# A change to a kernel

A Trainium2 kernel in Tile. Each change is traced through the code before it is run; then its result is given, and at the end why.

## The inputs

From the reference program:

~~~python
D_MODEL = 1024
BATCH = 1
SEQ = 128
DEPTH = 1
DEC_BATCH = 1
DEC_SEQ = 1024
PAST_LEN = 128
GRID_W = 64
N_HEADS_A = 8
DK_A = 64
DV_A = 2 * DK_A
E_A = N_HEADS_A * DV_A
N_HEADS_R = 8
DK_R = 64
DV_R = 2 * DK_R
E_R = N_HEADS_R * DV_R
CHUNK = 128
Q_BLOCK = 128
ROPE_BASE = 10000.0
QA_W = N_HEADS_A * 2 * DK_A
KA_W = N_HEADS_A * 2 * DK_A
VA_W = E_A
ZA_W = E_A
QR_W = N_HEADS_R * DK_R
KR_W = N_HEADS_R * DK_R
VR_W = E_R
ZR_W = E_R
IN_W = QA_W + KA_W + VA_W + ZA_W + QR_W + KR_W + VR_W + ZR_W
IN_SPLITS = (QA_W, QA_W + KA_W, QA_W + KA_W + VA_W, QA_W + KA_W + VA_W + ZA_W,
             QA_W + KA_W + VA_W + ZA_W + QR_W, QA_W + KA_W + VA_W + ZA_W + QR_W + KR_W,
             QA_W + KA_W + VA_W + ZA_W + QR_W + KR_W + VR_W)
DEEPNORM_ALPHA = (2.0 * DEPTH) ** 0.25
DEEPNORM_BETA = (8.0 * DEPTH) ** -0.25
MOD_EPS = 1e-6
LN_EPS = 1e-5
kernel_name = "diff_retention_adaln_prefix_step"
F32 = jnp.float32
_first_inputs = setup_inputs
~~~

The reference program's inputs, by name, type and shape:

~~~text
x_prompt: float32 [1, 128, 1024]
x_sample: float32 [1, 1024, 1024]
cache_attn_k: float32 [1, 1, 128, 8, 128]
cache_attn_v: float32 [1, 1, 128, 8, 128]
state_ret_fwd: float32 [1, 1, 8, 64, 128]
state_ret_bwd: float32 [1, 1, 8, 64, 128]
c: float32 [1, 1024]
c_ctx: float32 [1024]
w_mod: float32 [1, 1024, 3072]
b_mod: float32 [1, 3072]
w_in: float32 [1, 1024, 7168]
lam_params: float32 [1, 4, 64]
subln_g: float32 [1, 128]
ret_decay: float32 [1, 2, 8]
ret_gn_g: float32 [1, 1024]
w_pa: float32 [1, 1024, 1024]
w_pr: float32 [1, 1024, 1024]
w_gate: float32 [1, 1024, 2048]
b_gate: float32 [1, 2048]
w_out: float32 [1, 1024, 1024]
ln_g: float32 [1, 1024]
ln_b: float32 [1, 1024]
~~~

## The kernel

This version passes the check below. Parts that the changes do not touch are left out, as marked.

~~~python
import heapq
import math
from contextlib import ExitStack
import numpy as np
import concourse.bass as bass
import concourse.tile as tile
from concourse import mybir
from concourse._compat import with_exitstack
F32 = mybir.dt.float32
F32R = mybir.dt.float32r
AF = mybir.ActivationFunctionType
ALU = mybir.AluOpType
AX = mybir.AxisListType
PSUM = bass.MemoryType.PSUM
P = 128
D = 1024
KT = D // P
NL = 1024
NT = NL + P
NTILE = NT // P
NH = 8
CW = 384
NC = NT // CW
GRID_W = 64
ROPE_BASE = 10000.0
LAM_INIT = 0.8 - 0.6 * math.exp(-0.3 * 0)
ALPHA = 2.0 ** 0.25
MOD_EPS = 1e-6
LN_EPS = 1e-5
SWAP = [i ^ 1 for i in range(32)]
class Sched:
    LAG = 0.2
    def __init__(self):
        self.t = 0.0
        self.e = {"act": 0.0, "dve": 0.0, "pool": 0.0}
        self.q = []
        self.n = 0
        self.banks = {}
        self.pend = {}
        self.ready = {}
    def op(self, eng, cost, after=None):
        s = max(self.e[eng], self.t + self.LAG if after is None else after)
        self.e[eng] = s + cost
        return self.e[eng] + self.LAG
    def later(self, at, fn, tag=None):
        h = [fn]
        heapq.heappush(self.q, (at, self.n, h))
        self.n += 1
        if tag is not None:
            self.pend.setdefault(tag, []).append(h)
    @staticmethod
    def call(h):
        if h:
            h.pop()()
    def guard(self, tag, bufs):
        h = self.pend.get(tag, [])
        while len(h) >= bufs:
            self.call(h.pop(0))
    def due(self):
        while self.q and self.q[0][0] <= self.t:
            self.call(heapq.heappop(self.q)[2])
    def flush(self):
        while self.q:
            t, _, h = heapq.heappop(self.q)
            if h:
                self.t = max(self.t, t)
                self.call(h)
    def bank(self, tag):
        tok = [None]
        self.banks.setdefault(tag, []).append(tok)
        return tok
    def room(self, tag, bufs):
        h = self.banks.get(tag, [])
        if len(h) < bufs:
            return 0.0
        tok = h[-bufs]
        return lambda: tok[0]
    def spawn(self, gen):
        self.live.insert(0, gen)
    def run(self, streams, until):
        live = self.live = list(streams)
# ... lines 82 to 100 left out
def hybrid_step(ctx: ExitStack, tc: tile.TileContext, I: dict, O: dict):
    nc = tc.nc
    sch = Sched()
    done = {}
    def mm(out, lhsT, rhs, start, stop):
        n = rhs.free_size()
        sch.t += max(n / 2400, 0.107) if lhsT.dtype == F32R else max(n / 600, 0.214)
        nc.tensor.matmul(out, lhsT=lhsT, rhs=rhs, start=start, stop=stop)
    def tpose(out, in_):
        sch.t += 0.107
        nc.tensor.transpose(out, in_, ident)
    def act(out, in_, func=AF.Copy, after=None, **kw):
        nc.scalar.activation(out, in_, func, **kw)
        extra = sum(not isinstance(v, (int, float)) for v in kw.values())
        return sch.op("act", 0.06 + out.free_size() / 1200 + 0.09 * extra, after)
    def v_tt(out, a, b, op, after=None):
        nc.vector.tensor_tensor(out, a, b, op=op)
        return sch.op("dve", 0.07 + out.free_size() / 960, after)
    def v_ts(out, a, s1, s2, op0, op1=None, after=None, fast=False):
        kw = {} if op1 is None else {"op1": op1}
        nc.vector.tensor_scalar(out, a, s1, s2, op0=op0, **kw)
        return sch.op("dve", 0.12 + out.free_size() / (1920 if fast else 960), after)
    def v_stt(out, a, s, b, op0, op1, after=None, **kw):
        nc.vector.scalar_tensor_tensor(out, a, s, b, op0=op0, op1=op1, **kw)
        return sch.op("dve", 0.12 + a.free_size() / 960, after)
    def v_recip(out, a, after=None):
        nc.vector.reciprocal(out, a)
        return sch.op("dve", 0.07 + out.free_size() * 0.00625, after)
    def v_bn(out, a, after=None):
        nc.vector.bn_stats(out, a)
        return sch.op("dve", 0.07 + a.free_size() / 960, after)
    def p_tt(out, a, b, op, after=None):
        nc.gpsimd.tensor_tensor(out, a, b, op=op)
        return sch.op("pool", 0.2 + out.free_size() * (0.17 if op == ALU.pow else 0.00205), after)
    def p_ts(out, a, s1, op0, after=None):
        nc.gpsimd.tensor_scalar(out, a, s1, None, op0=op0)
        return sch.op("pool", 0.2 + out.free_size() * 0.0013, after)
    def hi_of(out, src, after=None):
        return act(out, src, after=after)
    def lo_of(eng, out, src, hi, after=None):
        return (v_tt if eng == "v" else p_tt)(out, src, hi.bitcast(F32), ALU.subtract, after)
    def rstd_of(out, var, eps, after=None):
        f = p_ts(out, var, eps, ALU.add, after)
        return p_tt(out, out, mhalf[:, 0:out.free_size()], ALU.pow, f)
    def dma(out, in_):
        nc.sync.dma_start(out=out, in_=in_)
# ... lines 147 to 157 left out
    const = ctx.enter_context(tc.tile_pool(name="const", bufs=1))
    big = ctx.enter_context(tc.tile_pool(name="big", bufs=1))
    wp = ctx.enter_context(tc.tile_pool(name="wp", bufs=2))
    pz = ctx.enter_context(tc.tile_pool(name="pz", bufs=1))
    PS = {}
    def psum_pool(es, tag, bufs):
        pool = es.enter_context(tc.tile_pool(name="ps_" + tag, bufs=bufs, space=PSUM, reuse_waits="tile"))
        PS[tag] = (pool, bufs)
        sch.banks.pop(tag, None)
    def room(tag):
        return sch.room(tag, PS[tag][1])
    def psum(tag, shape=(P, 512)):
        return PS[tag][0].tile(list(shape), F32, tag=tag, name=tag), sch.bank(tag)
    def room_of(tag):
        r = room(tag)
        return r() if callable(r) else r
    def bank_for_dense():
        dense_tags.append(dense_tags.pop(0))
        return dense_tags[-1]
    def psum_now(tag):
        t, tok = psum(tag)
        tok[0] = 0.0
        return t
# ... lines 181 to 183 left out
    Y = big.tile([P, 2, KT, NT], F32R, name="Y")
    ident = const.tile([P, P], F32, name="ident")
    ones = const.tile([P, 2], F32, name="ones")
    mhalf = const.tile([P, 16], F32, name="mhalf")
    bg = const.tile([P, 16], F32, name="bg")
    bm = const.tile([P, 24], F32, name="bm")
    subg = const.tile([P, 1], F32, name="subg")
    gng = const.tile([P, NH], F32, name="gng")
    nlam = const.tile([P, 1], F32, name="nlam")
    class Job:
        def __init__(self, kind, srcs, rhs, evac, gate=None, pool2=None, pre=None):
            self.kind, self.srcs, self.rhs, self.evac = kind, srcs, rhs, evac
            self.gate, self.pool2, self.pre = gate, pool2, pre
            self.raw, self.hi, self.lo = [], [], []
            self.ready = 0.0
        def load(self):
            for s in self.srcs:
                r = wp.tile([P, 1024], F32, tag="raw", name="raw", bufs=3)
                dma(r, s)
                self.raw.append(r)
        def split(self):
            for i, r in enumerate(self.raw):
                pool = self.pool2 if i else wp
                h = pool.tile([P, 1024], F32R, tag="whi", name="whi")
                l = pool.tile([P, 1024], F32R, tag="wlo", name="wlo")
                f = hi_of(h, r)
                self.ready = lo_of("p", l, r, h, f)
                self.hi.append(h)
                self.lo.append(l)
        def views(self):
            n = KT if self.kind == "W" else 4
            return [[t.rearrange("p (k c) -> p k c", k=n) for t in x] for x in (self.hi, self.lo)]
        def k_step(self, ps, hi, lo, k, cs):
            mm(ps, hi[0][:, k, :], self.rhs()[:, 0, k, cs], k == 0, False)
            mm(ps, hi[0][:, k, :], self.rhs()[:, 1, k, cs], False, False)
            mm(ps, lo[0][:, k, :], self.rhs()[:, 0, k, cs], False, k == KT - 1)
        def run(self):
# ... lines 221 to 236 left out
            else:
                for i in range(NTILE):
                    ts = slice(i * P, (i + 1) * P)
                    tag = bank_for_dense()
                    yield lambda: room_of(tag)
                    ps, tok = psum(tag)
                    for k in range(KT):
                        h, l = hi[k // 4][:, k % 4, :], lo[k // 4][:, k % 4, :]
                        r = self.rhs()
                        mm(ps[:, :256], r[:, 0, k, ts], h, k == 0, False)
                        mm(ps[:, :256], r[:, 0, k, ts], l, False, False)
                        mm(ps[:, :256], r[:, 1, k, ts], h, False, k == KT - 1)
                        if k % 4 == 3 and k < KT - 1:
                            yield 0
                    tok[0] = self.evac(i, ps[:, :256])
                    yield 0
    def dense(nxt, mark):
# ... lines 254 to 256 left out
        ahead.load()
        cur.split()
        while cur is not None:
            if ahead is not None:
                ahead.split()
                after = nxt()
                if after is not None:
# ... lines 264 to 269 left out
            cur, ahead = ahead, after
        done[mark] = True
    def y_of():
        return Y
    def phase_h(first):
        es = ExitStack()
        p0 = es.enter_context(tc.tile_pool(name="p0", bufs=1, reuse_waits="tile"))
        with es:
            xnT = p0.tile([P, KT, NT], F32, name="xnT")
            cond = p0.tile([P, KT, 2], F32, name="cond")
            sc = p0.tile([P, KT, 2], F32, name="sc")
            sh = p0.tile([P, KT, 2], F32, name="sh")
            xt = []
            def p0x(name):
                return p0.tile([P, D], F32, tag="xt", name=name, bufs=6)
            def load_x(i):
                t = p0x("xt")
                dma(t, I["x"][i])
                xt.append(t)
            load_x(0)
            dma(ident, I["ident"])
            dma(cond, I["cond"])
            for i in range(1, 6):
                load_x(i)
            nc.gpsimd.memset(ones, 1.0 / P)
            nc.gpsimd.memset(mhalf, -0.5)
            wm = {}
            def load_wm(j):
                for kind, nm in ((1, "w_scale"), (0, "w_shift")):
                    t = p0.tile([P, KT, P], F32, tag="wm", name="wm", bufs=5)
                    dma(t, I[nm][j] if kind else I[nm][j].rearrange("p (k c) -> p k c", c=P))
                    wm[kind, j] = t
            act(sc, cond, AF.Tanh, scale=0.5)
            v_stt(sc, sc, 1.0, cond, ALU.add, ALU.mult)
            v_ts(sc, sc, 0.5, None, ALU.mult)
            nrm = {}
            def stats(i):
                st = p0.tile([P, 2, 6], F32, tag="st", name="st", bufs=2)
                for g in range(2):
                    v_bn(st[:, g, :], xt[i][:, g * 512:(g + 1) * 512])
                mv = p0.tile([P, 2], F32, tag="mv", name="mv", bufs=3)
                nc.vector.bn_aggr(mv, st)
                rs = p0.tile([P, 2], F32, tag="rs", name="rs", bufs=3)
                rstd_of(rs[:, 0:1], mv[:, 1:2], MOD_EPS)
                nrm[i] = (mv, rs)
            scb = []
            stats(0)
            for i in range(NTILE):
                if i + 1 < NTILE:
                    stats(i + 1)
                mv, rs = nrm.pop(i)
                if i % 2:
                    v_stt(rs[:, 1:2], mv[:, 0:1], -1.0, rs[:, 0:1], ALU.mult, ALU.mult)
                    act(xt[i], xt[i], AF.Identity, scale=rs[:, 0:1], bias=rs[:, 1:2])
                else:
                    v_ts(xt[i], xt[i], mv[:, 0:1], rs[:, 0:1], ALU.subtract, ALU.mult, fast=True)
                for g in range(2):
                    tp = psum_now("tp")
                    for k in range(4):
                        kk = g * 4 + k
                        tpose(tp[:, k * P:(k + 1) * P], xt[i][:, kk * P:(kk + 1) * P])
                    act(xnT[:, g * 4:(g + 1) * 4, i * P:(i + 1) * P],
                        tp.rearrange("p (k c) -> p k c", k=4))
                if i + 6 < NTILE:
                    load_x(i + 6)
                if i == 2:
                    dma(bm, I["b_mod"])
                    load_wm(0)
                    first[0].load()
                    load_wm(1)
                    first[1].load()
                if i in (2, 3):
                    t = p0x("scb")
                    dma(t, I["cond_rows"][i - 2].partition_broadcast(P))
                    scb.append(t)
                if i == 5:
                    first[0].split()
                if i == 6:
                    for r in range(2):
                        th = pz.tile([P, NT], F32, tag="o_sb", name="th", bufs=2)
                        act(th[:, :D], scb[r], AF.Tanh, scale=0.5)
                        v_stt(scb[r], th[:, :D], 1.0, scb[r], ALU.add, ALU.mult)
            first[1].split()
            def mod(j):
                ps = psum_now("tp")
                for k in range(KT):
                    mm(ps[:, 0:2], wm[1, j][:, k, :], sc[:, k, :], k == 0, k == KT - 1)
                m1 = p0.tile([P, 2], F32, tag="mod", name="mod", bufs=2)
                w = wm[0, j].rearrange("p k c -> p (k c)")
                for r in range(2):
                    v_stt(p0x("junk"), w, 0.5, scb[r], ALU.mult, ALU.mult, accum_out=sh[:, j, r:r + 1])
                v_ts(m1, ps[:, 0:2], bm[:, 8 + j:9 + j], 1.0, ALU.add, ALU.add)
                v_ts(sh[:, j, :], sh[:, j, :], bm[:, j:j + 1], None, ALU.add)
                if j + 2 < KT:
                    load_wm(j + 2)
                hf = pz.tile([P, NT], F32, tag="o_sb", name="hf", bufs=2)
                for r, (a, b) in enumerate(((0, NL), (NL, NT))):
                    v_ts(hf[:, a:b], xnT[:, j, a:b], m1[:, r:r + 1], sh[:, j, r:r + 1], ALU.mult, ALU.add, fast=True)
                hi_of(Y[:, 0, j, :], hf)
                lo_of("p", Y[:, 1, j, :], hf, Y[:, 0, j, :])
            acc = [[psum_now(("dn", "dx", "a", "a", "a", "a")[3 * n + c]) for c in range(NC)] for n in range(2)]
            vw = [j.views() for j in first]
            mod(0)
            for k in range(KT):
                if k + 1 < KT:
                    mod(k + 1)
                for n, j in enumerate(first):
                    for c in range(NC):
                        j.k_step(acc[n][c][:, :CW], *vw[n], k, slice(c * CW, (c + 1) * CW))
        return acc
    def phase_a():
        es_ps = ExitStack()
        psum_pool(es_ps, "a", 4)
        psum_pool(es_ps, "dx", 1)
        R = {}
        P_A = {}
        def r_job(nm, p):
            def evac(c, ps):
                if c == 0:
                    R[nm, p] = P_A["pa"].tile([P, NT], F32, tag=nm, name=nm)
                f = act(R[nm, p][:, c * CW:(c + 1) * CW], ps)
                if c == NC - 1:
                    done[nm, p] = f
                return f
            return Job("W", [I["w_" + nm][p]], y_of, evac,
                       gate=lambda: 0.0 if p == 0 or ("core", 2 * p - 1) in done else None)
        def load_small():
            dma(bg, I["b_gate"])
            dma(subg, I["subln_g"])
            dma(gng, I["ret_gn_g"])
            p_ts(bg, bg, 0.5, ALU.mult)
            p_ts(subg, subg, (1.0 - LAM_INIT) * 0.25, ALU.mult)
            p_ts(gng, gng, 0.25, ALU.mult)
        first = [r_job("qr", 0), r_job("kr", 0)]
        acc = phase_h(first)
        es = ExitStack()
        pa = es.enter_context(tc.tile_pool(name="pa", bufs=1, reuse_waits="tile"))
        pw2 = es.enter_context(tc.tile_pool(name="pw2", bufs=1, reuse_waits="tile"))
        P_A["pa"] = pa
        for n, j in enumerate(first):
            for c in range(NC):
                j.evac(c, acc[n][c][:, :CW])
        dense_tags.append("dx")
        rc = pa.tile([P, NL], F32, name="rc")
        rsn = pa.tile([P, NL], F32, name="rsn")
        lg = pa.tile([P, 32], F32, name="lg")
        DT = pa.tile([P, NH, P], F32, name="DT")
        RE = pa.tile([P, 2, P], F32, name="RE")
        kdec = pa.tile([P, 16], F32, name="kdec")
        g128 = pa.tile([P, NH], F32, name="g128")
        def decays():
            rd = I["ret_decay"]
            dec = pa.tile([P, 32], F32, name="dec")
# ... lines 423 to 428 left out
            kx = pa.tile([P, 16], F32, name="kx")
            dma(kx, I["ret_kexp"])
            lp = pa.tile([P, 4, 64], F32, name="lp")
            dma(lp, I["lam_params"].partition_broadcast(P))
            dma(RE, I["ret_const"][:, 4:6])
            cst = pa.tile([P, 4, P], F32, tag="inn", name="cst", bufs=2)
# ... lines 435 to 437 left out
            lpr = pa.tile([P, 2, 64], F32, name="lpr")
            v_tt(lpr, lp[:, 0:4:2, :], lp[:, 1:4:2, :], ALU.mult)
            sm = pa.tile([P, 2], F32, name="lsm")
# ... lines 441 to 443 left out
            y = pa.tile([P, 32], F32, name="y")
# ... lines 445 to 447 left out
            s = pa.tile([P, 32], F32, name="s")
            s2 = pa.tile([P, 32], F32, name="s2")
            acc = pa.tile([P, 32], F32, name="acc")
            yc = pa.tile([P, 32], F32, name="yc")
# ... lines 452 to 461 left out
            big_y = pa.tile([P, 32], mybir.dt.uint32, name="big_y")
            v_ts(big_y, y, 0.5, None, ALU.is_gt)
            ln = pa.tile([P, 32], F32, name="ln")
# ... lines 465 to 472 left out
            for h in range(NH):
                ef = pz.tile([P, CW], F32, tag="tz", name="ef", bufs=2)
                eb = pa.tile([P, CW], F32, tag="rt", name="eb", bufs=2)
# ... lines 476 to 479 left out
                v_tt(DT[:, h, :], ef[:, :P], eb[:, :P], ALU.add)
        def k_parts(dst, hb, lb):
            for m in range(2):
                r, o = slice(m * 64, m * 64 + 64), slice(64 - m * 64, 128 - m * 64)
                dma(dst(r, m), hb[r])
                dma(dst(o, m), lb[r])
        def cache():
            ts = {}
            for n, nm in enumerate(("ck", "cv")):
                ts[nm] = pa.tile([P, NTILE * P], F32, tag=f"KD{n}", name="cache")
                dma(ts[nm][:, :NH * P], I[nm].rearrange("p h c -> p (h c)"))
            yield sch.t + 8.0
            for nm in ("ck", "cv"):
                t = ts[nm][:, :NH * P]
                hh = pa.tile([P, NL], F32, tag="QD", name="ch")
                ll = pa.tile([P, NL], F32, tag="SS", name="cl")
# ... lines 496 to 508 left out
        def qk_job(kind, h):
            k = kind == "k"
            st = {}
            def evac(c, ps):
# ... lines 513 to 515 left out
                if c == 0:
                    st["h"] = pa.tile([P, NT], F32R, tag="qkh", name="qkh")
                    st["l"] = pa.tile([P, NT], F32R, tag="qkl", name="qkl")
                hh, ll = st["h"], st["l"]
                sw = pz.tile([P, CW], F32, tag="tz", name="sw", bufs=2)
                rt = pa.tile([P, CW], F32, tag="rt", name="rt", bufs=2)
# ... lines 522 to 548 left out
        def v_job(p):
            def evac(i, ps):
                hh = pz.tile([P, CW], F32R, tag="goh", name="vh", bufs=2)[:, :256].rearrange("p (h d) -> p h d", h=2)
                ll = pz.tile([P, CW], F32R, tag="gol", name="vl", bufs=2)[:, :256].rearrange("p (h d) -> p h d", h=2)
# ... lines 553 to 555 left out
                if i == NTILE - 1:
                    nv = pa.tile([P, 256], F32, tag="nv", name="nv")
# ... lines 558 to 564 left out
        def vr_job(p):
            def evac(i, ps):
                if i == 0:
                    R["vr", p] = pa.tile([P, NTILE, 256], F32, tag="vr", name="vr")
                f = act(R["vr", p][:, i, :], ps)
                if i == NTILE - 1:
                    done["vr", p] = f
                return f
            return Job("V", [I["w_vr"][p, 0], I["w_vr"][p, 1]], y_of, evac, pool2=pw2)
        GR = ((0, 4), (4, 4), (8, 1))
        NCH = NL // P
        def core():
            yield from decays()
            yield from cache()
            for p in range(4):
                yield lambda: done.get(("vr", p))
                qr, kr, vr = R["qr", p], R["kr", p], R["vr", p]
                RT = pa.tile([P, 2, P], F32, tag="RT", name="RT")
                for d in range(2):
                    rt_f = act(RT[:, d, :], RE[:, d, :], AF.Exp, scale=lg[:, 16 + d * 4 + p:17 + d * 4 + p])
                KD = [pa.tile([P, NTILE, 2, 64], F32, tag=f"KD{e}", name="KD") for e in range(2)]
# ... lines 586 to 596 left out
                for e in range(2):
# ... lines 598 to 600 left out
                    QD = pa.tile([P, NL], F32, tag="QD", name="QD")
# ... lines 602 to 605 left out
                    U = pa.tile([P, NTILE, P], F32, tag="U", name="U")
                    SS = pa.tile([P, NCH, P], F32, tag="SS", name="SS")
# ... lines 608 to 625 left out
                    osb = pa.tile([P, NTILE, P], F32, tag="U", name="osb")
                    stt = pa.tile([P, NTILE, 6], F32, tag="stt", name="stt")
                    mv = pa.tile([P, NTILE, 2], F32, tag="mvr", name="mvr")
                    def inner(g0, gn):
                        ips, tok = psum("a", (P, 4, P))
                        for i in range(gn):
                            ts = slice((g0 + i) * P, (g0 + i + 1) * P)
                            mm(ips[:, i, :], kr[rows, ts], qr[rows, ts], True, True)
                        t = pa.tile([P, 4, P], F32, tag="inn", name="inn", bufs=2)
                        tok[0] = v_tt(t[:, :gn], ips[:, :gn], DT[:, h:h + 1, :].to_broadcast([P, gn, P]), ALU.mult)
                        return g0, gn, t, tok[0]
# ... lines 637 to 662 left out
                    rstd = pa.tile([P, NTILE], F32, tag="rstd", name="rstd")
                    f = rstd_of(rstd, mv[:, :, 1], LN_EPS, f)
                    normed = [None]
                    def norm():
                        for c in range(NTILE):
                            normed[0] = v_ts(osb[:, c, :], osb[:, c, :], mv[:, c, 0:1], rstd[:, c:c + 1],
                                             ALU.subtract, ALU.mult, fast=True)
                    sch.later(f, norm)
                    yield lambda: normed[0]
                    on = pz.tile([P, NT], F32, tag="o_sb", name="on", bufs=2)
# ... lines 673 to 688 left out
        def last_evac(c, ps):
            f = last(c, ps)
            if c == NC - 1:
                done["A"] = True
            return f
# ... lines 694 to 702 left out
    def gate_out(c, ps, o, dst, h):
        cs = slice(c * CW, (c + 1) * CW)
        sch.guard("silu", 1)
        sch.guard("tz", 2)
        tz = pz.tile([P, CW], F32, tag="tz", name="tz", bufs=2)
        hh = pz.tile([P, CW], F32R, tag="goh", name="goh", bufs=2)
# ... lines 709 to 715 left out
        def silu():
            f = v_stt(tz, tz, 1.0, zc, ALU.add, ALU.mult, f2)
            sch.later(p_tt(tz, tz, o, ALU.mult, f), fin, "tz")
        sch.later(f2, silu, "silu")
        def fin():
            ll = pz.tile([P, CW], F32R, tag="gol", name="gol", bufs=2)
            f = hi_of(hh, tz)
            lo_of("p", ll, tz, hh, f)
            dma(dst[0, h, :, cs], hh.bitcast(F32))
            dma(dst[1, h, :, cs], ll.bitcast(F32))
            if c == NC - 1:
                done["gate_out", h, dst is OAd] = True
        return f2
    def phase_b():
        Kt, Vt, Qt, OS, eps = {}, {}, {}, {}, {}
        W = []
        state = {"tp": 0, "fin": 0}
        def load_k(h):
            t = pb.tile([P, 2, 1280], F32R, tag="K", name="K", bufs=2)
            dma(t.bitcast(F32), Kd[h])
            Kt[h] = t
        vseq = [(h, g) for h in range(NH) for g in range(3)]
        def load_v():
            if vseq:
                h, g = vseq.pop(0)
                t = Vt[h, g] = pb.tile([P, 2, 3, P], F32R, tag="V", name="V", bufs=4)
                dma(t.bitcast(F32), Vd[h, :, :, 3 * g:3 * g + 3])
        def load_vp(h):
            t = Vt[h, 3] = pb.tile([P, 2, 1, P], F32R, tag="Vp", name="Vp", bufs=2)
            dma(t.bitcast(F32), Vd[h, :, :, 9:10])
        def load_q(h, c):
            n = 256 if c < 4 else P
            cs = slice(c * 256, c * 256 + n)
            a = pb.tile([P, 2, 256], F32R, tag="QH", name="QH", bufs=2)
            b = pb.tile([P, 256], F32R, tag="QL", name="QL", bufs=2)
            src = Qh[h].rearrange("(m p) t -> p m t", m=2)
            for r in range(2):
                dma(a[r * 64:(r + 1) * 64, :, :n].bitcast(F32), src[:, :, cs])
            dma(b[:, :n].bitcast(F32), Ql[h, :, cs])
            Qt[h, c] = (a, b)
        seq = [(h, c) for h in range(NH) for c in range(5)]
        def softmax_stream():
            n = 0
            yield sch.t + 8.0
            for si, (h, c) in enumerate(seq):
                if c == 0:
                    eps[h] = pb.tile([P, NTILE], F32, tag="eps", name="eps", bufs=3)
# ... lines 763 to 766 left out
                K = Kt[h]
                QH, QL = Qt[h, c]
                lat = c < 4
                w = 1152 if lat else P
                for t in range(2 if lat else 1):
                    yield lambda: 0.0 if state["tp"] >= n - 4 and state["fin"] >= n - 1 else None
                    qs = slice(t * P, (t + 1) * P)
                    E = [pb.tile([P, 1152], F32, tag=f"E{m}", name="E", bufs=5 - 3 * m) for m in range(2)]
                    s = pb.tile([P, 2, 2], F32, tag="s", name="s", bufs=3)
                    mx = pb.tile([P, 2, 2], F32, tag="mx", name="mx", bufs=3)
                    nm = pb.tile([P, 2], F32, tag="nm", name="nm", bufs=3)
                    def fin(E=E, s=s, w=w, e2=eps[h][:, 2 * c + t:2 * c + t + 1]):
                        r = pb.tile([P, 2], F32, tag="r", name="r", bufs=3)
                        if w > P:
                            v_tt(s[:, :, 0], s[:, :, 0], s[:, :, 1], ALU.add)
                        v_recip(r[:, 0:1], s[:, 1, 0:1])
                        v_stt(r[:, 1:2], s[:, 0, 0:1], nlam, r[:, 0:1], ALU.mult, ALU.mult)
                        W.append([E[0], v_stt(E[0][:, :w], E[1][:, :w], r[:, 1:2], E[0][:, :w], ALU.mult, ALU.add)])
                        v_stt(e2, s[:, 0, 0:1], LN_EPS, s[:, 0, 0:1], ALU.mult, ALU.mult)
                        state["fin"] += 1
                    for m in range(2 if lat else 1):
                        if lat:
# ... lines 789 to 804 left out
                            f = sch.op("dve", 0.09)
                            def exps(m=m, S1=S1, S2=S2, tok1=tok1, tok2=tok2, f=f, E=E, s=s, nm=nm, fin=fin):
                                Em = E[m].rearrange("p (b k) -> p b k", b=3)
                                tok2[0] = act(Em[:, 1:3, :], S2[:, :, :CW], AF.Exp, after=f, bias=nm[:, m:m + 1],
                                              accum_out=s[:, m, 1:2])
                                tok1[0] = act(Em[:, 0, :], S1[:, :CW], AF.Exp, after=f, bias=nm[:, m:m + 1],
                                              accum_out=s[:, m, 0:1])
                                if m:
                                    sch.later(tok1[0], fin)
# ... lines 814 to 830 left out
        def rms(h, o_sb, ms):
            yield lambda: ms[1] if len(ms) == 2 else None
            rs = pb.tile([P, NTILE], F32, tag="rs", name="rs", bufs=2)
# ... lines 834 to 838 left out
            rt = pb.tile([NTILE, P], F32, tag="rst", name="rst", bufs=2)
            tok[0] = act(rt, tp[0:NTILE, :P])
            dma(RSd[h], rt)
            for c in range(NC):
                rb = pb.tile([P, CW], F32, tag="rec", name="rb")
# ... lines 844 to 850 left out
        def pv_stream():
            used = 0
            for h in range(NH):
                yield lambda: 0.0 if h < 2 or ("gate_out", h - 2, True) in done else None
                o_sb = pz.tile([P, NT], F32, tag="o_sb", name="o_sb", bufs=2)
                ms = [pb.tile([P, NTILE], F32, tag="ms", name="ms", bufs=2)]
# ... lines 857 to 859 left out
                for c in range(5):
# ... lines 861 to 870 left out
                    def pv(g):
                        for kt, hi, lo in g[0]:
                            V, vk = (Vt[h, kt // 3], kt % 3) if lat else (Vt[h, 3], 0)
                            first, last = kt == tiles[0], kt == tiles[-1]
                            mm(o[:, :n], V[:, 0, vk, :], hi, first, False)
                            mm(o[:, :n], V[:, 0, vk, :], lo, False, False)
                            mm(o[:, :n], V[:, 1, vk, :], hi, False, last)
                            if c == 3 and kt % 3 == 2:
                                load_v()
                    prev = None
                    for g in groups:
# ... lines 882 to 886 left out
                        hi = pb.tile([P, 2, 256], F32R, tag="wTh", name="wTh", bufs=2)
                        lo = pb.tile([P, 2, 256], F32R, tag="wTl", name="wTl", bufs=2)
                        m = len(g)
                        f = hi_of(hi[:, :m, :n], tp[:, :m, :n])
                        def low(lo=lo[:, :m, :n], tp=tp[:, :m, :n], hi=hi[:, :m, :n], f=f, tok=tok):
                            tok[0] = lo_of("v", lo, tp, hi, f)
                        sch.later(f, low)
# ... lines 894 to 909 left out
                    sq = pb.tile([P, 256], F32, tag="sq", name="sq", bufs=2)
                    act(sq[:, :n], o[:, :n], AF.Square)
                    otok[0] = act(o_sb[:, cs], o[:, :n], scale=subg)
                    def post(sq=sq, c=c, nq=nq, ms=ms, f=otok[0]):
                        yield f
                        yield room("tp")
                        sp, tok = psum("tp")
                        for q in range(nq):
                            mm(sp[:, 2 * q:2 * q + 2], sq[:, q * P:(q + 1) * P], ones, True, True)
                        tok[0] = v_ts(ms[0][:, 2 * c:2 * c + nq], sp[:, 0:2 * nq:2], 1.0, None, ALU.mult)
                        if c == 4:
                            ms.append(tok[0])
# ... lines 922 to 924 left out
        def z_job(h):
            def evac(c, ps):
                return gate_out(c, ps, OS[h][:, c * CW:(c + 1) * CW], OAd, h)
            return Job("W", [I["w_za"][h]], y_of, evac, gate=lambda: done.get(("attn", h)))
        def zr_job(h):
            t = {}
            def pre(c):
                t[c] = pz.tile([P, CW], F32, tag="gt", name="gt", bufs=2)
                dma(t[c], ONd[h, :, c * CW:(c + 1) * CW])
            def evac(c, ps):
                return gate_out(c, ps, t[c], ORd, h)
            return Job("W", [I["w_zr"][h]], y_of, evac, pre=pre)
        def g_job(j):
            def evac(c, ps):
                t = pz.tile([P, CW], F32, tag="gt", name="gt", bufs=2)
                f = act(t, ps, AF.Tanh, scale=0.5, bias=bg[:, j:j + 1])
                dma(Gd[j, :, c * CW:(c + 1) * CW], t)
                return f
            return Job("W", [I["w_gate"][j]], y_of, evac)
        D_ = {}
        def merge_in(kind, j, c):
# ... lines 946 to 952 left out
            g = pz.tile([P, CW], F32, tag="gt", name="gt", bufs=2)
# ... lines 954 to 956 left out
            else:
                m = pz.tile([P, CW], F32, tag="tz", name="tz", bufs=2)
                dma(m, Td[j, :, cs])
                D_[kind, j, c] = g, m
        def pr_job(j):
            def pre(c):
                merge_in(0, j, c)
                if c:
                    dma(Y[:, c - 1, j, :].bitcast(F32), OAd[c - 1, j])
            def evac(c, ps):
                t = D_[0, j, c]
                f = v_stt(t, t, 1.0, ps, ALU.add, ALU.mult)
                dma(Td[j, :, c * CW:(c + 1) * CW], t)
                merge_in(0, j, c + 1)
                return f
            return Job("W", [I["w_pr"][j]], lambda: D_["X"], evac, pre=pre)
        def w_out_load(n):
            if n in (3, 4):
                r = D_["pd"].tile([P, D], F32, tag="y", name="wo", bufs=2)
            else:
                r = wp.tile([P, 1024], F32, tag="raw", name="raw", bufs=3)
            dma(r, I["w_out"][n // 4, n % 4])
            D_["wo", n] = r
        def w_out_split(n):
            g, k2 = divmod(n, 4)
            r3 = D_.pop(("wo", n)).rearrange("p (k c) -> p k c", k=2)
            hs = Y[:, 0, 2 * k2:2 * k2 + 2, g * 512:(g + 1) * 512]
            ls = Y[:, 1, 2 * k2:2 * k2 + 2, g * 512:(g + 1) * 512]
            f = hi_of(hs, r3)
            lo_of("v" if n % 2 else "p", ls, r3, hs, f)
        def pa_job(j):
            def pre(c):
                merge_in(1, j, c)
                if j == KT - 1 and c == 0:
                    for n in range(5):
                        w_out_load(n)
            def evac(c, ps):
                X = D_["X"]
# ... lines 995 to 1035 left out
        pb = es.enter_context(tc.tile_pool(name="pb", bufs=1, reuse_waits="tile"))
# ... lines 1037 to 1042 left out
        for _ in range(4):
# ... lines 1044 to 1047 left out
        pd = es_d.enter_context(tc.tile_pool(name="pd", bufs=1, reuse_waits="tile"))
        D_["pd"] = pd
        X = D_["X"] = pd.tile([P, 2, KT, NT], F32R, name="X")
# ... lines 1051 to 1053 left out
        def x_loads():
            for k in range(KT):
                yield lambda: 0.0 if ("gate_out", k, False) in done else None
                for s in range(2):
                    dma(X[:, s, k, :].bitcast(F32), ORd[s, k])
                yield sch.t + 4.5
        def ada_gate():
            yield lambda: 0.0 if ("gate_out", NH - 1, True) in done else None
            yield sch.t + 5.0
            scb = [pz.tile([P, NT], F32, tag="o_sb", name="o_sb", bufs=2) for _ in range(2)]
            junk = pd.tile([P, D], F32, tag="gl", name="junk", bufs=1)
# ... lines 1065 to 1070 left out
            gc = pd.tile([P, 2, KT], F32, name="gc")
            for j in range(KT):
                w = pd.tile([P, D], F32, tag="y", name="gw", bufs=2)
# ... lines 1074 to 1084 left out
            gt = pd.tile([16, P], F32, name="gtr")
            tok[0] = act(gt, tp[0:16, :P])
            dma(gated, gt)
            gl = D_["gl"] = pd.tile([P, D], F32, tag="gl", name="gl", bufs=1)
            dma(gl, gated[0:8].rearrange("t d -> (t d)").partition_broadcast(P))
            for nm in ("ln_g", "ln_b"):
                t = D_[nm] = pz.tile([P, NT], F32, tag="o_sb", name="o_sb", bufs=2)
# ... lines 1092 to 1097 left out
        def out_stream():
            for i in range(NTILE):
                ts = slice(i * P, (i + 1) * P)
                sch.guard("y", 2)
                y = pd.tile([P, D], F32, tag="y", name="y", bufs=2)
                xt = wp.tile([P, 1024], F32, tag="raw", name="raw", bufs=3)
                dma(xt, I["x"][i])
                gl = D_["gl"]
                if i == NTILE - 1:
                    gl = wp.tile([P, 1024], F32, tag="raw", name="raw", bufs=3)
                    dma(gl, gated[8:16].rearrange("t d -> (t d)").partition_broadcast(P))
                st = pd.tile([P, 2, 6], F32, tag="st", name="st", bufs=2)
# ... lines 1110 to 1122 left out
                mv = pd.tile([P, 2], F32, tag="mv", name="mv", bufs=2)
                nc.vector.bn_aggr(mv, st)
                rs = pd.tile([P, 1], F32, tag="rs", name="rs", bufs=2)
                f = rstd_of(rs, mv[:, 1:2], LN_EPS, f + 0.1)
                def fin(i=i, y=y, mv=mv, rs=rs):
                    for g in range(2):
                        gs = slice(g * 512, (g + 1) * 512)
                        v_stt(y[:, gs], y[:, gs], mv[:, 0:1], lng[:, gs], ALU.subtract, ALU.mult)
                        v_stt(y[:, gs], y[:, gs], rs, lnb[:, gs], ALU.mult, ALU.add)
                        dma(O["y"][i, :, gs], y[:, gs])
# ... lines 1133 to 1143 left out
        for _ in b:
            pass
def _constants():
    f = np.float32
    n_freq = 16
    inv = (f(ROPE_BASE) ** (-np.arange(n_freq, dtype=f) / f(n_freq))).astype(f)
    n = np.arange(NL)
    ang = np.concatenate([(n // GRID_W).astype(f)[:, None] * inv, (n % GRID_W).astype(f)[:, None] * inv], axis=-1)
    cos, sin = np.cos(ang).astype(f), np.sin(ang).astype(f)
    pair = (np.arange(P) % 64) // 2
    sign = np.where(np.arange(P) % 2 == 0, -1.0, 1.0).astype(f)
    rope_c = np.ascontiguousarray(cos[:, pair].T)
    rope_s = np.ascontiguousarray(sin[:, pair].T * sign[:, None])
    j, i = np.arange(P)[:, None], np.arange(P)[None, :]
    tab = np.zeros((P, 6, P), f)
    tab[:, 0] = np.maximum(i - j, 0)
    tab[:, 1] = np.maximum(j - i, 0)
    tab[:, 2] = (i >= j) * 0.125
    tab[:, 3] = (j >= i) * 0.125
    tab[:, 4] = i + 1
    tab[:, 5] = P - i
    kexp = np.zeros((P, 16), f)
    kexp[:, :8] = (P - 1 - np.arange(P))[:, None]
    kexp[:, 8:] = np.arange(P)[:, None]
    return {"rope_c": rope_c, "rope_s": rope_s, "ident": np.eye(P, dtype=f), "ret_const": tab, "ret_kexp": kexp}
def _cols(w):
    n = w.shape[1] // P
    return w.reshape(KT, P, n, P).transpose(2, 1, 0, 3).reshape(n, P, KT * P)
def _rows(w, width, per):
    g = w.shape[1] // width
    return w.reshape(KT // per, per, P, g, width).transpose(3, 0, 2, 1, 4).reshape(g, KT // per, P, per * width)
def _col(v):
    return v.reshape(-1, P).T
def _layout(a):
    w_in = a["w_in"][0]
    names = (("qa", 1024), ("ka", 1024), ("va", 1024), ("za", 1024), ("qr", 512), ("kr", 512), ("vr", 1024), ("zr", 1024))
    out, off = {}, 0
    for nm, n in names:
        w = w_in[:, off:off + n]
        off += n
        out["w_" + nm] = _rows(w, 256, 4) if nm in ("va", "vr") else _cols(w)
    out["x"] = np.concatenate([a["x_sample"][0], a["x_prompt"][0]], axis=0).reshape(NTILE, P, D)
    out["cond"] = np.stack([a["c"][0], a["c_ctx"]]).reshape(2, KT, P).transpose(2, 1, 0)
    wm = a["w_mod"][0]
    out["w_scale"] = _cols(wm[:, D:2 * D]).reshape(8, P, KT, P)
    out["w_shift"] = wm[:, :D].T.reshape(8, P, D)
    out["w_adag"] = wm[:, 2 * D:].T.reshape(8, P, D)
    out["b_mod"] = _col(a["b_mod"][0])
    out["cond_rows"] = np.stack([a["c"][0], a["c_ctx"]])
    out["ck"] = a["cache_attn_k"][0, 0].transpose(2, 1, 0)
    out["cv"] = a["cache_attn_v"][0, 0]
    out["s0"] = np.concatenate([a["state_ret_fwd"][0, 0], a["state_ret_bwd"][0, 0]], axis=1)
    out["lam_params"] = a["lam_params"][0]
    out["subln_g"] = a["subln_g"][0].reshape(P, 1)
    out["ret_decay"] = a["ret_decay"][0]
    out["ret_gn_g"] = _col(a["ret_gn_g"][0])
    out["w_pa"] = _cols(a["w_pa"][0])
    out["w_pr"] = _cols(a["w_pr"][0])
    out["w_gate"] = _cols(a["w_gate"][0])
    out["b_gate"] = _col(a["b_gate"][0])
    out["w_out"] = _rows(a["w_out"][0], 512, 2)
# ... lines 1205 to 1208 left out
_OUTS = {"y": (NTILE, P, D), "nk": (NH, P, P), "nv": (P, D), "st": (NH, P, P)}
def kernel(**inputs):
# ... lines 1211 to 1213 left out
    from concourse.bass_utils import run_bass_kernel_spmd as _run
    nc = _bacc.Bacc("TRN2", target_bir_lowering=False, num_devices=1)
    arrays, ins, outs = {}, {}, {}
    for name, a in _layout({k: np.asarray(v) for k, v in inputs.items()}).items():
        a = np.ascontiguousarray(a)
        arrays[f"in_{name}"] = a
        ins[name] = nc.dram_tensor(f"in_{name}", a.shape, _mybir.dt.from_np(a.dtype), kind="ExternalInput").ap()
    for name, shape in _OUTS.items():
        outs[name] = nc.dram_tensor(f"out_{name}", shape, _mybir.dt.float32, kind="ExternalOutput").ap()
    with _tile.TileContext(nc) as tc:
        hybrid_step(tc, ins, outs)
    r = _run(nc, [arrays], core_ids=[0]).results[0]
    y = r["out_y"].reshape(NT, D)
    nk = r["out_nk"].transpose(2, 0, 1).reshape(1, 1, P, NH, P)
    nv = r["out_nv"].reshape(1, 1, P, NH, P)
    st = r["out_st"]
    return (
        np.ascontiguousarray(y[NL:]).reshape(1, P, D),
        np.ascontiguousarray(y[:NL]).reshape(1, NL, D),
        np.ascontiguousarray(nk),
# ... lines 1234 to 1238 left out
~~~

## The check

Each version is built for the chip and then run in the instruction-level simulator with its race detector on. The run must end, and the outputs must be finite and agree with the reference within bounds. A version can fail by a data race, a semaphore race, a deadlock, NaN or inf, wrong values, a read of memory that it has not written, or a refusal by the build. The simulator fills memory that was never written with NaN and refuses most reads of bytes that still belong to an earlier tile. Tile gives a tile its slot at its first write; tiles of one tag take their slots in the order in which the code first writes them, while other ready work may be reordered; a deadlock over slots is found when the kernel is built.

## Change 1, to the kernel above

~~~diff
--- before.py
+++ after.py
@@ -27,6 +27,7 @@
 ALPHA = 2.0 ** 0.25
 MOD_EPS = 1e-6
 LN_EPS = 1e-5
+SHIFT_PE = (1, 4, 7)
 SWAP = [i ^ 1 for i in range(32)]
 class Sched:
     LAG = 0.2
@@ -279,26 +280,29 @@
             cond = p0.tile([P, KT, 2], F32, name="cond")
             sc = p0.tile([P, KT, 2], F32, name="sc")
             sh = p0.tile([P, KT, 2], F32, name="sh")
+            m1 = p0.tile([P, KT, 2], F32, name="m1")
             xt = []
             def p0x(name):
-                return p0.tile([P, D], F32, tag="xt", name=name, bufs=6)
+                return p0.tile([P, D], F32, tag="xt", name=name, bufs=4)
             def load_x(i):
                 t = p0x("xt")
                 dma(t, I["x"][i])
                 xt.append(t)
+            wm = {}
+            def load_wm(kind, j):
+                t = wm[kind, j] = p0.tile([P, D], F32, tag="wm", name="wm", bufs=4)
+                dma(t, I["w_scale" if kind else "w_shift"][j])
             load_x(0)
             dma(ident, I["ident"])
             dma(cond, I["cond"])
-            for i in range(1, 6):
-                load_x(i)
+            load_x(1)
+            dma(bm, I["b_mod"])
+            load_x(2)
+            load_wm(1, 0)
+            load_x(3)
+            load_wm(1, 1)
             nc.gpsimd.memset(ones, 1.0 / P)
             nc.gpsimd.memset(mhalf, -0.5)
-            wm = {}
-            def load_wm(j):
-                for kind, nm in ((1, "w_scale"), (0, "w_shift")):
-                    t = p0.tile([P, KT, P], F32, tag="wm", name="wm", bufs=5)
-                    dma(t, I[nm][j] if kind else I[nm][j].rearrange("p (k c) -> p k c", c=P))
-                    wm[kind, j] = t
             act(sc, cond, AF.Tanh, scale=0.5)
             v_stt(sc, sc, 1.0, cond, ALU.add, ALU.mult)
             v_ts(sc, sc, 0.5, None, ALU.mult)
@@ -312,7 +316,23 @@
                 rs = p0.tile([P, 2], F32, tag="rs", name="rs", bufs=3)
                 rstd_of(rs[:, 0:1], mv[:, 1:2], MOD_EPS)
                 nrm[i] = (mv, rs)
-            scb = []
+            def times_cond(w, dst, b, one):
+                ps = psum_now("tp")
+                w = w.rearrange("p (k c) -> p k c", c=P)
+                for k in range(KT):
+                    mm(ps[:, 0:2], w[:, k, :], sc[:, k, :], k == 0, k == KT - 1)
+                if one:
+                    v_ts(dst, ps[:, 0:2], b, 1.0, ALU.add, ALU.add)
+                else:
+                    v_ts(dst, ps[:, 0:2], b, None, ALU.add)
+            def scale(j):
+                times_cond(wm[1, j], m1[:, j, :], bm[:, 8 + j:9 + j], True)
+                if j + 4 < KT:
+                    load_wm(1, j + 4)
+                else:
+                    load_wm(0, j - 4)
+            scb = [p0.tile([P, D], F32, name="scb") for _ in range(2)]
+            junk = p0.tile([P, D], F32, name="junk")
             stats(0)
             for i in range(NTILE):
                 if i + 1 < NTILE:
@@ -330,41 +350,38 @@
                         tpose(tp[:, k * P:(k + 1) * P], xt[i][:, kk * P:(kk + 1) * P])
                     act(xnT[:, g * 4:(g + 1) * 4, i * P:(i + 1) * P],
                         tp.rearrange("p (k c) -> p k c", k=4))
-                if i + 6 < NTILE:
-                    load_x(i + 6)
-                if i == 2:
-                    dma(bm, I["b_mod"])
-                    load_wm(0)
+                if i + 4 < NTILE:
+                    load_x(i + 4)
+                if 0 <= i < 2:
+                    load_wm(1, i + 2)
+                if i >= 2:
+                    scale(i - 2)
+                if i == 4:
+                    for r in range(2):
+                        dma(scb[r], I["cond_rows"][r].partition_broadcast(P))
                     first[0].load()
-                    load_wm(1)
+                if i == 5:
                     first[1].load()
-                if i in (2, 3):
-                    t = p0x("scb")
-                    dma(t, I["cond_rows"][i - 2].partition_broadcast(P))
-                    scb.append(t)
-                if i == 5:
-                    first[0].split()
-                if i == 6:
-                    for r in range(2):
-                        th = pz.tile([P, NT], F32, tag="o_sb", name="th", bufs=2)
-                        act(th[:, :D], scb[r], AF.Tanh, scale=0.5)
-                        v_stt(scb[r], th[:, :D], 1.0, scb[r], ALU.add, ALU.mult)
+            scale(KT - 1)
+            for r in range(2):
+                th = pz.tile([P, NT], F32, tag="o_sb", name="th", bufs=2)
+                act(th[:, :D], scb[r], AF.Tanh, scale=0.5)
+                v_stt(scb[r], th[:, :D], 1.0, scb[r], ALU.add, ALU.mult)
+            first[0].split()
             first[1].split()
             def mod(j):
-                ps = psum_now("tp")
-                for k in range(KT):
-                    mm(ps[:, 0:2], wm[1, j][:, k, :], sc[:, k, :], k == 0, k == KT - 1)
-                m1 = p0.tile([P, 2], F32, tag="mod", name="mod", bufs=2)
-                w = wm[0, j].rearrange("p k c -> p (k c)")
-                for r in range(2):
-                    v_stt(p0x("junk"), w, 0.5, scb[r], ALU.mult, ALU.mult, accum_out=sh[:, j, r:r + 1])
-                v_ts(m1, ps[:, 0:2], bm[:, 8 + j:9 + j], 1.0, ALU.add, ALU.add)
-                v_ts(sh[:, j, :], sh[:, j, :], bm[:, j:j + 1], None, ALU.add)
-                if j + 2 < KT:
-                    load_wm(j + 2)
+                w = wm[0, j]
+                if j in SHIFT_PE:
+                    times_cond(w, sh[:, j, :], bm[:, j:j + 1], False)
+                else:
+                    for r in range(2):
+                        v_stt(junk, w, 0.5, scb[r], ALU.mult, ALU.mult, accum_out=sh[:, j, r:r + 1])
+                    v_ts(sh[:, j, :], sh[:, j, :], bm[:, j:j + 1], None, ALU.add)
+                if j + 4 < KT:
+                    load_wm(0, j + 4)
                 hf = pz.tile([P, NT], F32, tag="o_sb", name="hf", bufs=2)
                 for r, (a, b) in enumerate(((0, NL), (NL, NT))):
-                    v_ts(hf[:, a:b], xnT[:, j, a:b], m1[:, r:r + 1], sh[:, j, r:r + 1], ALU.mult, ALU.add, fast=True)
+                    v_ts(hf[:, a:b], xnT[:, j, a:b], m1[:, j, r:r + 1], sh[:, j, r:r + 1], ALU.mult, ALU.add, fast=True)
                 hi_of(Y[:, 0, j, :], hf)
                 lo_of("p", Y[:, 1, j, :], hf, Y[:, 0, j, :])
             acc = [[psum_now(("dn", "dx", "a", "a", "a", "a")[3 * n + c]) for c in range(NC)] for n in range(2)]
@@ -373,9 +390,15 @@
             for k in range(KT):
                 if k + 1 < KT:
                     mod(k + 1)
-                for n, j in enumerate(first):
-                    for c in range(NC):
-                        j.k_step(acc[n][c][:, :CW], *vw[n], k, slice(c * CW, (c + 1) * CW))
+                for part in range(2):
+                    for n, (hi, lo) in enumerate(vw):
+                        for c in range(NC):
+                            ps, cs = acc[n][c][:, :CW], slice(c * CW, (c + 1) * CW)
+                            if part == 0:
+                                mm(ps, hi[0][:, k, :], Y[:, 0, k, cs], k == 0, False)
+                                mm(ps, lo[0][:, k, :], Y[:, 0, k, cs], False, False)
+                            else:
+                                mm(ps, hi[0][:, k, :], Y[:, 1, k, cs], False, k == KT - 1)
         return acc
     def phase_a():
         es_ps = ExitStack()
@@ -1185,8 +1208,9 @@
     out["x"] = np.concatenate([a["x_sample"][0], a["x_prompt"][0]], axis=0).reshape(NTILE, P, D)
     out["cond"] = np.stack([a["c"][0], a["c_ctx"]]).reshape(2, KT, P).transpose(2, 1, 0)
     wm = a["w_mod"][0]
-    out["w_scale"] = _cols(wm[:, D:2 * D]).reshape(8, P, KT, P)
-    out["w_shift"] = wm[:, :D].T.reshape(8, P, D)
+    out["w_scale"] = _cols(wm[:, D:2 * D])
+    by_row, by_col = wm[:, :D].T.reshape(8, P, D), _cols(wm[:, :D])
+    out["w_shift"] = np.stack([by_col[j] if j in SHIFT_PE else by_row[j] for j in range(KT)])
     out["w_adag"] = wm[:, 2 * D:].T.reshape(8, P, D)
     out["b_mod"] = _col(a["b_mod"][0])
     out["cond_rows"] = np.stack([a["c"][0], a["c_ctx"]])
~~~

### Trace

1. The hunks, in order.
 - `SHIFT_PE = (1, 4, 7)`: a module constant, used by the kernel and by `_layout`.
 - `m1` becomes one `[P, KT, 2]` tile. Tag "xt" goes from 6 to 4 slots. Tag "wm" goes from 5 to 4 slots, with `load_wm(kind, j)`. The early DMAs are reordered.
 - New `times_cond` (one "tp" bank, eight matmuls, one `v_ts`) and `scale(j)`. New `scb` (two tiles) and `junk`, all in `p0`, untagged.
 - The `NTILE` loop: load distance 4, `scale(i - 2)`, and the moved `scb`, `first[0]` and `first[1]` loads.
 - After the loop: `scale(7)`, the tanh of `scb`, both splits, and a new `mod`.
 - The accumulation loop: three products per bank, issued in two parts.
 - `_layout`: `w_scale` stays flat; `w_shift` mixes two layouts.

2. Tag "xt", 4 slots. Loads 0, 1, 2, 3 come first. At i=0, after the transposes of `xt[0]`, `load_x(4)` takes its slot. At i=3, `stats(4)` reads `xt[4]`, written at i=0. At i=4, `load_x(8)` replaces `xt[4]`, whose readers all precede it. At i=7, `stats(8)` reads `xt[8]`. `junk` and `scb` no longer use this tag, so four slots suffice.

3. Tag "wm", 4 slots. First writes: (1,0), (1,1) up front; (1,2) at i=0, (1,3) at i=1. At i=2, `scale(0)` reads (1,0) and then loads (1,4). `scale(3)` loads (1,7). `scale(4)` reads (1,4) and loads (0,0). The loop ends with `scale(6)`, which loads (0,2), and `scale(7)` loads (0,3). `mod(0)` reads (0,0) and loads (0,4); `mod(3)` loads (0,7). Each replaced tile is four earlier and its last read is already issued. No cycle here.

4. Is every scalar written before `mod` reads it? `m1[:, j, :]` is written by `scale(0..7)`, all before `mod(0)`. `bm` is loaded before the loop. `sc` is formed by `act`, `v_stt`, `v_ts` before `scale(0)`. `sh[:, j, :]` is written by both arms of `mod`. All have writers.

5. The arithmetic of the two arms. `sc` is 0.5·(tanh(c/2)+1)·c, which is silu. The PE arm multiplies it by `by_col[j]`, viewed "p (k c) -> p k c": the row index is the contraction and c the output channel, as for the scale weights. The other arm multiplies `by_row[j]` by 0.5 and by (tanh+1)·c and sums along the row. Both give the same number. `_cols` gives (8, 128, 1024) and `by_row` is (8, 128, 1024), so `np.stack` is sound. `w_scale` is now (8, 128, 1024), matching the `[P, D]` tile.

6. PSUM. `times_cond` opens with start at k=0 in its own "tp" tile, read by VectorE at fp32, which the Trainium skill allows (PSUM, engine access). In the six accumulators, start is set only on `hi`·Y0 at k=0 and stop on `hi`·Y1 at k=7. The tags are dn, dx, a, a, a, a, a different bank each, so no start clears another group's bits. Part 1 adds without start. The three products match `k_step`.

7. Space in `p0`. The large tiles before: 36864 + 6·4096 + 5·4096 = 81920 bytes. After, with `scb` counted as two slots: 36864 + (4+4+2+1)·4096 = 81920. `m1` adds 64 bytes and the "mod" ring of two slots, padded to 32 bytes each, leaves. The total does not grow, and is less if the `scb` tiles share one slot.

8. How many slots do the `scb` tiles get? The line is `scb = [p0.tile([P, D], F32, name="scb") for _ in range(2)]`. No tag and no `bufs` is given, and the pool is `bufs=1`. The default tag is the given name, so both tiles have tag scb and share one slot. The old code took both from "xt" with `bufs=6`, so it never had this.

9. Follow that slot. At i=4, `dma(scb[r], I["cond_rows"][r]...)` writes `scb[0]` first; it takes the slot. The next DMA is the first write of `scb[1]`, and needs `scb[0]` released. The release waits for every accessor of `scb[0]`: the tanh, the `v_stt` in place, and the `v_stt(junk, w, 0.5, scb[0], ...)` of `mod(0)`, `mod(2)`, `mod(3)`, `mod(5)`, `mod(6)`.

10. Can those readers run without `scb[1]`? `mod(0)` with r=1 reads `scb[1]` and writes `junk`. `mod(2)` with r=0 reads `scb[0]` and writes the same `junk` later, so it is ordered behind the former. Also `wm[0, 6]` takes the slot of `wm[0, 2]`, whose last reader at r=1 uses `scb[1]`. So `scb[1]` waits for `scb[0]`, `scb[0]` waits for `mod(6)`, and `mod(6)` waits for `scb[1]`. The cycle closes, whatever reordering happens elsewhere.

11. Remaining places. `first[0].load()` and `first[1].load()` use two of three "raw" slots, and their splits take both slots of "whi" and "wlo". `th` and `hf` rotate through "o_sb", each read before its slot is next written. The "tp" pool's creation is left out; each tile there has its readers straight after it.

12. Weighing. The layouts, accumulation flags and the rings of "xt" and "wm" hold. The one fault is the single slot for two `scb` tiles that live together; it is met when the kernel is built, before any value exists. It rests on the default tag being the shared name. If the two tiles were given separate slots, nothing else printed would fail. The forecast is a deadlock over slots.

Verdict before the run: it deadlocks (chance of passing: 22 in 100).

### Result

The version deadlocked.

~~~text
DeadlockException: Deadlock detected!
Tile scb_132 (needed by I-300, InstDMACopy from kernel.py::147) is waiting for a slot of tag 'scb' (without tag= or offset=, a tile's tag is its name) of pool 'p0' (bufs=1); all of that tag's slots are held by scb_131.
If the tiles on a line above must be live at the same time, raise bufs= for their tag or give some of them another tag.
  line 1247, in kernel: with _tile.TileContext(nc) as tc:
~~~

## Trying a fix

Steps 8 to 10 found this fault. The message's scb_132 is the second tile of the list, its writer I-300 the second cond_rows DMA, and scb_131 the first tile, holding the only slot of tag 'scb' in pool 'p0' (bufs=1). A repair can supply two slots.

~~~diff
--- before.py
+++ after.py
@@ -332,5 +332,5 @@
                 else:
                     load_wm(0, j - 4)
-            scb = [p0.tile([P, D], F32, name="scb") for _ in range(2)]
+            scb = [p0.tile([P, D], F32, name="scb", bufs=2) for _ in range(2)]
             junk = p0.tile([P, D], F32, name="junk")
             stats(0)
~~~

With bufs=2 each tile of tag scb has its own slot, so the second DMA no longer waits for readers that need it. The pool grows by 4096 bytes per partition; by step 7 the large tiles then total 81920, as before the change. That is a small risk of space. A fault hidden behind the deadlock in left-out lines is the larger one. Chance of passing: 88 in 100.

The patched version passed the check.

The run confirms the cure: with two slots for tag `scb`, the patched version builds and its outputs agree; it was not run on a chip. It adds no order and keeps the whole change. It gives up one more 4096-byte slot in `p0`, which the run shows to fit. The code shows no other place to mend: `junk`, the other untagged [P, D] tile, is made once.

## Why change 1 failed

The rule that decides is the one for names: without `tag=` or `offset=`, a tile's tag is its name, and tiles of one tag share as many slots as `bufs` gives. The failing line gives no `bufs`, so the value of `p0` holds. Before the change both rows came from `p0x("scb")`, that is from tag "xt" with `bufs=6`, where each had its own slot.

On a chip. The build stops while the instructions are being ordered, so no program exists and nothing reaches a chip.

The trace in hindsight. The forecast was right, and by the real cause. Step 8 decided it, and steps 9 and 10 closed the cycle through `junk`; the named readers `mod(0)`, `mod(2)`, `mod(3)`, `mod(5)`, `mod(6)` match `SHIFT_PE`. The sums of step 7 recount to 81920 bytes on both sides.

The message settles the doubt left in step 7, whether the `scb` tiles share a slot. Step 11 rests on the left-out creation of the "tp" pool. Step 12's claim that nothing else printed would fail with separate slots is borne out: the patched version changes only the slot count and passes.

To carry over. When several tiles of one pool carry one tag, or one name and no tag, count how many must be live together against the `bufs` that holds for them, the call's own or else the pool's, and follow the first one to its last reader.
